# A change to a kernel

A Trainium2 kernel in Tile. Each change is traced through the code before it is run; then its result is given, and at the end why.

## The inputs

From the reference program:

~~~python
D_MODEL = 2048
BATCH = 1
SEQ = 512
DEPTH = 1
N_META = 16
CHUNK = 128
PAD = CHUNK - N_META
A_HEADS = 8
A_DK = 64
A_DV = 2 * A_DK
Q_W = A_HEADS * 2 * A_DK
V_W = A_HEADS * A_DV
D_SSM = D_MODEL
S_HEADDIM = 64
S_HEADS = D_SSM // S_HEADDIM
S_GROUPS = 4
S_HPG = S_HEADS // S_GROUPS
S_STATE = 128
S_CONV = 4
CONV_DIM = D_SSM + 2 * S_GROUPS * S_STATE
SPLIT_SIZES = [Q_W, Q_W, V_W, V_W, D_SSM, CONV_DIM, S_HEADS, D_MODEL, D_MODEL]
P_IN = sum(SPLIT_SIZES)
SPLIT_IDX = [int(v) for v in np.cumsum(SPLIT_SIZES)[:-1]]
EPS = 1e-6
NEG = -1e30
kernel_name = 'hybrid_diffattn_ssd_gated_merge'
_first_inputs = setup_inputs
_narrow_inputs = setup_inputs
~~~

The reference program's inputs, by name, type and shape:

~~~text
x: float32 [1, 512, 2048]
meta: float32 [16, 2048]
norm_g: float32 [1, 2048]
w_in: float32 [1, 2048, 13344]
conv_w: float32 [1, 4, 3072]
conv_b: float32 [1, 3072]
dt_bias: float32 [1, 32]
a_log: float32 [1, 32]
d_skip: float32 [1, 32]
ssm_norm_g: float32 [1, 2048]
lam_q1: float32 [1, 64]
lam_k1: float32 [1, 64]
lam_q2: float32 [1, 64]
lam_k2: float32 [1, 64]
subln_g: float32 [1, 128]
w_br_attn: float32 [1, 1024, 2048]
w_br_ssm: float32 [1, 2048, 2048]
w_out: float32 [1, 2048, 2048]
final_g: float32 [2048]
~~~

## The kernel

This version passes the check below. Parts that the changes do not touch are left out, as marked.

~~~python
from contextlib import ExitStack
import numpy as np
import concourse.bass as bass
import concourse.tile as tile
from concourse import mybir
from concourse._compat import with_exitstack
from concourse.masks import make_identity
F32 = mybir.dt.float32
F32R = mybir.dt.float32r
AF = mybir.ActivationFunctionType
ALU = mybir.AluOpType
PSUM = bass.MemoryType.PSUM
DRAM = bass.MemoryType.DRAM
P = 128
D = 2048
S = 512
M = 16
L = S + M
HL = L // 2
KT = D // P
NT = S // P
OUT = (KT, P, S)
EPS = 1e-6
NH = 8
NG = 4
HPG = 8
LAM_INIT = 0.2
FAR = 1e33
MA_FIRST = 4
C_Q, C_K, C_V, C_G, C_Z, C_X = 0, 1024, 2048, 3072, 4096, 6144
C_B, C_C, C_DT, C_MA, C_MS = 8192, 8704, 9216, 9248, 11296
ORDER = ("P1", "P6", "P7", "P4", "P2", "P3", "P5")
ORDER_FIRST = ("P1", "P2")
ORDER_REST = ("P6", "P7", "P4", "P3", "P5")
K_IN = (list(range(8)), list(range(8, 16)))
K_ATT = ([0, 2, 4, 6], [1, 3, 5, 7])
K_OUT = (list(range(0, KT, 2)), list(range(1, KT, 2)))
K_SSM = ([4 * g + j for g in range(NG) for j in range(2)], [4 * g + 2 + j for g in range(NG) for j in range(2)])
def plan():
    def gate(name, i):
        return (name, i, "S", "in", [({"ma": C_MA, "ms": C_MS, "z": C_Z}[name] + 256 * i, 256)])
    jobs = [("kva", 0, "A", "in", [(C_K, P), (C_V, P)]),
            ("ma", 0, "F", "in", [(C_MA, 256)]), ("dt", 0, "F", "dt", [(0, 32)]),
            ("ma", 1, "F", "in", [(C_MA + 256, 256)])]
    for h in range(NH):
        jobs.append(("kv", h, "S", "in", [(C_K + P * h, P), (C_V + P * h, P)]))
        jobs.append(("qg", h, "S", "in", [(C_Q + P * h, P), (C_G + P * h, P)]))
    jobs += [gate("ma", i) for i in range(2, MA_FIRST)]
    for g in range(NG):
        jobs.append(("bc", g, "S", "in", [(C_B + P * g, P), (C_C + P * g, P)]))
    for j in range(8):
        jobs.append(("xs", j, "S", "in", [(C_X + 256 * j, 256)]))
    rest = [("ma", i) for i in range(MA_FIRST, 8)] + [("ms", i) for i in range(8)]
    for g in range(NG):
        jobs += [gate("z", 2 * g), gate("z", 2 * g + 1)]
        for _ in range((2, 2, 2, 6)[g]):
            jobs.append(gate(*rest.pop(0)))
    for i in range(8):
        jobs.append(("ya", i, "F", "att", [(256 * i, 256)]))
    for i in range(8):
        jobs.append(("ys", i, "S", "ssm", [(256 * i, 256)]))
    for i in range(8):
        jobs.append(("out", i, "F" if i == 0 else "S", "out", [(256 * i, 256)]))
    return jobs
def halves(mat):
    return {"in": K_IN, "att": K_ATT, "ssm": K_SSM, "out": K_OUT}[mat]
def pack_weights(mats):
    out = []
    for _, _, form, mat, cols in plan():
# ... lines 70 to 79 left out
        else:
            if mat == "dt":
                w = np.concatenate([w, np.zeros_like(w)])
            kt = 1024 // w.shape[2]
            out.append(w.reshape(-1, kt, P, w.shape[2]).transpose(0, 2, 1, 3).reshape(-1, P, 1024))
    return np.ascontiguousarray(np.concatenate(out, axis=0))
@with_exitstack
def block_kernel(ctx, tc, t_in, out):
    nc = tc.nc
    act, dve, pool, pe, sp = nc.scalar, nc.vector, nc.gpsimd, nc.tensor, nc.sync
    wd = t_in["w_all"]
    jobs = plan()
    const = ctx.enter_context(tc.tile_pool(name="const", bufs=1))
    wp = ctx.enter_context(tc.tile_pool(name="wp", bufs=1))
    xb = ctx.enter_context(tc.tile_pool(name="xb", bufs=1))
    dram = ctx.enter_context(tc.tile_pool(name="dram", bufs=1, space=DRAM))
    pss = ctx.enter_context(tc.tile_pool(name="pss", bufs=1, space=PSUM))
    def side_ps():
        return pss.tile([P, 512], F32, tag="s", bufs=4, name="s_ps")
    def dense_ps():
        return psd.tile([P, 512], F32, tag="d", bufs=ps_bufs, name="d_ps")
    d_ths = dram.tile([KT, P, S], F32, name="d_ths")
    d_tha = dram.tile([KT, P, S], F32, name="d_tha")
    d_t1 = dram.tile([KT, P, S], F32, name="d_t1")
    d_yg = dram.tile([2, 2, P, 8, 256], F32, name="d_yg")
    d_oa = dram.tile([2, 2, P, 4, 256], F32, name="d_oa")
    d_acs = dram.tile([32, S], F32, name="d_acs")
    d_dt = dram.tile([32, L], F32, name="d_dt")
    d_x = dram.tile([24, P, L], F32, name="d_x")
    d_sz = dram.tile([KT, P, S], F32, name="d_sz")
    tiles_of = []
    n_tiles = 0
    for _, _, form, mat, _ in jobs:
        n = 2 if form == "A" else {"att": 2, "dt": 1}.get(mat, 4)
        tiles_of.append(list(range(n_tiles, n_tiles + n)))
        n_tiles += n
    WB = 5
    wt = {}
    wstate = {"next": 0, "done": 0}
    def pump(most=1 << 30):
        while wstate["next"] < min(wstate["done"] + WB, n_tiles, most):
            i = wstate["next"]
            w = wp.tile([P, 1024], F32, tag="w", bufs=WB, name="w")
            sp.dma_start(w, wd[i])
            wt[i] = w
            wstate["next"] += 1
    def release(n=1):
        wstate["done"] += n
        pump()
    def split(src, n=512):
        h = wp.tile([P, 512], F32R, tag="wh", bufs=5, name="wh")
        l = wp.tile([P, 512], F32R, tag="wl", bufs=5, name="wl")
        act.activation(h[:, :n], src, AF.Copy)
        dve.tensor_tensor(l[:, :n], src, h[:, :n].bitcast(F32), ALU.subtract)
        return h, l
    def padd(dst, a, b):
        pool.tensor_tensor(dst, a, b, ALU.add)
    def psub(dst, a, b):
        pool.tensor_tensor(dst, a, b, ALU.subtract)
    def vsub(dst, a, b):
        dve.tensor_tensor(dst, a, b, ALU.subtract)
    def vadd(dst, a, b):
        dve.tensor_tensor(dst, a, b, ALU.add)
    def pmul(dst, a, b):
        pool.tensor_tensor(dst, a, b, ALU.mult)
    tasks, active = [], []
    pace = {"space": 3, "since": 1 << 30, "max": 3, "steps": 1}
    def run_side():
        pace["since"] += 1
        if tasks and len(active) < pace["max"] and pace["since"] >= pace["space"]:
            active.append(tasks.pop(0))
            pace["since"] = 0
        for g in list(active):
            if next(g, 0) is not None:
                active.remove(g)
    def drain():
        while tasks or active:
            run_side()
    xv = {}
    TOK = {"P1": "B11", "P5": "T1", "P6": "T2", "P7": "T3", "P4": "T4", "P2": "B21", "P3": "B22"}
    parity = [0]
    def strassen(ji, width, lo, dst, fin, end=None, first=None):
        mat = jobs[ji][3]
        kp = 4 if mat == "att" else 8
        nu = kp // 4
        st = {}
        def block(b, u):
            at = {"A11": 0, "A21": 1, "A22": 2, "A12": 3}[b] * nu + u
            return wt[tiles_of[ji][at // 2]][:, (at % 2) * 512:(at % 2 + 1) * 512]
        def ahead(b, u):
            return wt[tiles_of[first][("A11", "A12").index(b)]][:, u * 512:(u + 1) * 512]
        def sums(p, u):
            us = slice(u * 512, (u + 1) * 512)
            pump()
            if p == "P6":
                if u == 0:
                    parity[0] ^= 1
                    for i in range(2):
                        st[("S1", "S2")[i]] = wp.tile([P, 1024], F32, tag=("S", "So")[i ^ parity[0]], bufs=1, name="S")
                vadd(st["S1"][:, us], block("A21", u), block("A22", u))
                vsub(st["S2"][:, us], st["S1"][:, us], block("A11", u))
            elif p == "P7":
                vsub(block("A21", u), block("A11", u), block("A21", u))
            elif p == "P3":
                vsub(block("A12", u), block("A12", u), st["S2"][:, us])
        def prep(p, u, block=block):
            pump()
            if p in ("P5", "P6"):
                return split(st["S1" if p == "P5" else "S2"][:, u * 512:(u + 1) * 512])
            r = split(block({"P1": "A11", "P7": "A21", "P4": "A22", "P2": "A12", "P3": "A12"}[p], u))
            if u == nu - 1:
                release(({"P1": 1, "P2": 1} if block == ahead else {"P7": 2, "P4": 1, "P3": 1}).get(p, 0))
            return r
        def ctile(tag):
            st[tag] = wp.tile([P, HL], F32, tag={"u4": "c1"}.get(tag, tag), bufs=1, name=tag)
            return st[tag][:, :width]
        def place(f, n, a, b=None):
            d = dst(f, n)
            for e, i, j in (d if isinstance(d, list) else [(d, width - d.shape[-1], width)]):
                if b is None:
                    act.activation(e, a[:, i:j], AF.Copy)
                else:
                    vadd(e, a[:, i:j], b[:, i:j])
            return d
        def quadrant(f, n, a, b=None):
            d = place(f, n, a, b)
            later(lambda: fin(f, n, d), 0 if end else 1)
        def post(p, ps):
            a = ps[:, :width]
            if p == "P1":
                act.activation(ctile("c1"), a, AF.Copy)
            elif p == "P6":
                vadd(ctile("u2"), a, st["c1"][:, :width])
                if first is not None:
                    quadrant(0, 0, st["u3"])
            elif p == "P7":
                vadd(ctile("u3"), a, st["u2"][:, :width])
            elif p == "P4":
                quadrant(1, 0, a, st["u3"])
            elif p == "P2":
                if first is not None:
                    vadd(ctile("u3"), a, st["c1"][:, :width])
                else:
                    quadrant(0, 0, a, st["c1"])
            elif p == "P3":
                vadd(ctile("u4"), a, st["u2"][:, :width])
                if end:
                    end(0, 1, st["u4"][:, :width])
                    end(1, 1, st["u3"][:, :width])
            else:
                ds = [place(f, 1, a, st[b]) for f, b in ((1, "u3"), (0, "u4"))]
                for f, d in zip((1, 0), ds):
                    later(lambda f=f, d=d: fin(f, 1, d), 0 if end else 1)
        def mm(p, u, h, l):
            if u == 0:
                st["ps"] = dense_ps()
            ps = st["ps"]
            xh, xl = xv[TOK[p]]
            for k in range(4):
                kk = 4 * u + k
                ks = slice(k * P, (k + 1) * P)
                for i, (a, x) in enumerate(((h, xh), (h, xl), (l, xh))):
                    pe.matmul(ps[:, :width], lhsT=a[:, ks], rhs=x[:, kk, lo:lo + width],
                              start=(kk == 0 and i == 0), stop=(kk == kp - 1 and i == 2))
            if u == nu - 1:
                later(lambda: post(p, ps))
        def unit(p, u, part):
            src = ahead if part is ORDER_FIRST else block
            return (lambda: sums(p, u)), (lambda: prep(p, u, src)), (lambda hl: mm(p, u, *hl))
        for part in (ORDER,) if first is None else (ORDER_FIRST, ORDER_REST):
            for p in part:
                for u in range(nu):
                    yield unit(p, u, part)
    def plain(ji, evac, lo=0, width=256, banks=None):
        mat = jobs[ji][3]
        nc_ = len(tiles_of[ji])
        st = {}
        def prep(c, u):
            pump()
            r = split(wt[tiles_of[ji][c]][:, u * 512:(u + 1) * 512])
            if u == 1:
                release(1)
            return r
        def tok(kk):
            if mat in ("att", "out"):
                return ("B11", "B12") if kk % 2 == 0 else ("B21", "B22"), kk // 2
            return ("B11", "B12") if kk < 8 else ("B21", "B22"), kk % 8
        def mm(c, u, h, l):
            first, last = c == 0 and u == 0, c == nc_ - 1 and u == 1
            if first:
                st["b"] = banks() if banks else [dense_ps() for _ in range(4)]
            for f in range(2):
                for n in range(2):
                    b = st["b"][2 * f + n]
                    for k in range(2):
                        q, ki = tok(4 * c + 2 * u + k)
                        xh, xl = xv[q[n]]
                        cs = slice(k * 2 * P + f * P, k * 2 * P + (f + 1) * P)
                        for i, (a, x) in enumerate(((h, xh), (h, xl), (l, xh))):
                            pe.matmul(b[:, :width], lhsT=a[:, cs], rhs=x[:, ki, lo:lo + width],
                                      start=(first and k == 0 and i == 0), stop=(last and k == 1 and i == 2))
                    if last:
                        evac(f, n, b[:, :width])
        for c in range(nc_):
            for u in range(2):
                yield None, (lambda c=c, u=u: prep(c, u)), (lambda hl, c=c, u=u: mm(c, u, *hl))
    SUMS, LOOK = 2, 3
    summed, waiting, posts = [], [], []
    def later(fn, units=1):
        if units == 0:
            fn()
        else:
            posts.append([units, fn])
    def run_posts():
        due, rest = [], []
        for e in posts:
            e[0] -= 1
            (rest if e[0] >= 0 else due).append(e)
        posts[:] = rest
        for _, fn in due:
            fn()
    def run_unit():
        hl, mm, beside, after = waiting.pop(0)
        mm(hl)
        run_posts()
        if after is not None:
            later(after, 6)
        if beside:
            for _ in range(pace["steps"]):
                run_side()
    def prepare():
        prep, *rest = summed.pop(0)
        waiting.append((prep(), *rest))
        if len(waiting) > LOOK:
            run_unit()
    def dense(units, beside=True, after=None, before=None):
        units = list(units)
        for i, (sums, prep, mm) in enumerate(units):
            if len(summed) >= SUMS:
                prepare()
            if before and i in before:
                before[i]()
            if sums:
                sums()
            summed.append((prep, mm, beside, after if i == len(units) - 1 else None))
    def flush_units():
        while summed:
            prepare()
        while waiting:
            run_unit()
    def flush():
        flush_units()
        while posts:
            run_posts()
    job_at = {(j[0], j[1]): ji for ji, j in enumerate(jobs)}
    def cload(name, shape, pl=None):
        t = (pl or const).tile(shape, F32, name=f"c_{name}")
        sp.dma_start(t, t_in[name])
        return t
    def xslot(pl, tag, shape):
        n = shape[0] * shape[1]
        t = pl.tile([P, 8 * (256 if pl is yp else HL)], F32R, tag=tag, bufs={"x": 8, "y": 6}[tag], name=tag)
        return t[:, :n].rearrange("p (k n) -> p k n", k=shape[0])
    def xsplit(dst, src, ks, eng=dve):
        h, l = dst
        act.activation(h[:, ks], src, AF.Copy)
        eng.tensor_tensor(l[:, ks], src, h[:, ks].bitcast(F32), ALU.subtract)
    gn = cload("norm_g", [P, KT])
    actx = ExitStack()
    yp = None
    ps_bufs = 3
    psd = actx.enter_context(tc.tile_pool(name="psd", bufs=1, space=PSUM))
    pso = actx.enter_context(tc.tile_pool(name="pso", bufs=1, space=PSUM))
    xt = actx.enter_context(tc.tile_pool(name="xt", bufs=1))
    gq = actx.enter_context(tc.tile_pool(name="gq", bufs=2))
    stx = ExitStack()
    st0 = stx.enter_context(tc.tile_pool(name="st0", bufs=1))
    xw = [xslot(xb, "x", (1, D))[:, 0].bitcast(F32) for _ in range(2)]
    xw += [xslot(xt, "y", (1, D))[:, 0].bitcast(F32) for _ in range(2)]
    rb = xslot(xt, "y", (2, HL)).bitcast(F32)
    for v in ("B11", "B22", "B21"):
        xv[v] = tuple(xslot(xb, "x", (8, HL)) for _ in range(2))
    xv["B12"] = tuple(xslot(xt, "y", (8, HL)) for _ in range(2))
    mw = wp.tile([P, 1024], F32, tag="S", bufs=1, name="S")
    quad = {v: st0.tile([P, 8, HL], F32, tag="q" + v, name=f"q_{v}") for v in ("B11", "B12", "B21", "B22")}
    QI = {"B11": 0, "B12": 1, "B22": 2, "B21": 3}
    q11, q12, q22, q21 = (quad[v] for v in ("B11", "B12", "B22", "B21"))
    HK = (slice(0, 4), slice(4, 8))
    def quad_load(v):
        for ks in HK:
            sp.dma_start(quad[v][:, ks], t_in["xT"][QI[v], :, ks])
    def token_load(t):
        sp.dma_start(xw[t], t_in["x"][t * P:(t + 1) * P])
# ... lines 373 to 375 left out
    token_load(1)
    quad_load("B11")
    pump(1)
    quad_load("B21")
    pump(2)
    token_load(2)
    token_load(3)
    quad_load("B12")
    pump(4)
    quad_load("B22")
    lv = st0.tile([P, 4, 64], F32, name="lv")
    sp.dma_start(lv, t_in["lam"])
    gat = cload("subln_g", [P, 1])
    ident = const.tile([P, P], F32, name="ident")
    make_identity(nc, ident)
    ones = const.tile([P, 1], F32, name="ones")
    pool.memset(ones, 1.0)
    mhalf = const.tile([P, 8], F32, name="mhalf")
    pool.memset(mhalf, -0.5)
    r5 = const.tile([P, NT + 1], F32, name="r5")
    ss = const.tile([P, NT + 1, 2], F32, name="ss")
    s5 = const.tile([P, NT + 1], F32, name="s5")
    nlam = const.tile([P, 1], F32, name="nlam")
    ls = const.tile([P, 2], F32, name="ls")
    dve.memset(ss, 0.0)
    MC = 2
    def squares(x, at, col, i):
        act.activation(x, x, AF.Square, accum_out=ss[at, col, i:i + 1])
    def token_scale(n):
# ... lines 405 to 418 left out
        for j in range(2):
            c = 2 * n + j + n
            pe.matmul(ps[:, j * P:(j + 1) * P], lhsT=r5[:, c:c + 1].to_broadcast([P, P]), rhs=ident,
                      start=True, stop=True)
        act.activation(rb[:, n, 8:], ps[:, :2 * P], AF.Copy)
        if n == 0:
            ps = side_ps()
            pe.matmul(ps[:, :M], lhsT=r5[:M, MC:MC + 1].to_broadcast([M, P]), rhs=ident[:M, :M],
                      start=True, stop=True)
            act.activation(rb[:, :, :8], ps[:, :M].rearrange("p (n t) -> p n t", n=2), AF.Copy)
    def raw(v, ks):
        g0, n = 8 * (int(v[1]) - 1), int(v[2]) - 1
        for k in range(ks.start, ks.stop):
            q = quad[v][:, k]
            dve.scalar_tensor_tensor(q, q, gn[:, g0 + k:g0 + k + 1], rb[:, n], ALU.mult, ALU.mult)
        xsplit(xv[v], quad[v][:, ks], ks)
    def x_t(v, d, p, m):
        for ks in HK:
            vsub(d[:, ks], p[:, ks], m[:, ks])
            xsplit(xv[v], d[:, ks], ks)
    def late(v, d, p, m):
        xv[v] = tuple(xslot(*((xb, "x") if v == "T1" else (xt, "y")), (8, HL)) for _ in range(2))
        x_t(v, d, p, m)
    def lam():
        for i in range(2):
            dve.tensor_tensor(lv[:, i, :], lv[:, 2 * i, :], lv[:, 2 * i + 1, :], ALU.mult)
        dve.tensor_reduce(ls, lv[:, 0:2, :], mybir.AxisListType.X, ALU.add)
        act.activation(ls, ls, AF.Exp)
        dve.scalar_tensor_tensor(nlam, ls[:, 1:2], -LAM_INIT, ls[:, 0:1], ALU.add, ALU.subtract)
        dve.tensor_scalar(gat, gat, 0.5 * (1.0 - LAM_INIT), None, ALU.mult)
    def natural(t, n):
        return [(t[:, 8 * n:8 * n + 8], 0, 8), (t[:, M + 256 * n:M + 256 * (n + 1)], 8, HL)]
    def gate_job(name, idx, spill):
        th = {}
        def dst(f, n):
            if f not in th:
                th[f] = gq.tile([P, S], F32, tag="gth", bufs=2, name="gth")
            return th[f][:, 256 * n:256 * (n + 1)]
        def fin(f, n, d):
            def squash():
                act.activation(d, d, AF.Tanh, scale=0.5)
                act.activation(d, d, AF.Copy, scale=0.5, bias=0.5)
                if n == 1:
                    sp.dma_start(spill[2 * idx + f], th[f])
            later(squash, 1)
        return strassen(job_at[name, idx], 256, 8, dst, fin)
    def plain_gate(idx):
        th = {}
        def evac(f, n, b):
            if n == 0:
                th[f] = gq.tile([P, S], F32, tag="gth", bufs=2, name="gth")
            d = th[f][:, 256 * n:256 * (n + 1)]
            if f == 0:
                act.activation(d, b, AF.Tanh, scale=0.5)
            else:
                dve.tensor_copy(d, b)
            def squash():
                if f == 1:
                    act.activation(d, d, AF.Tanh, scale=0.5)
                act.activation(d, d, AF.Copy, scale=0.5, bias=0.5)
                if n == 1:
                    sp.dma_start(d_tha[2 * idx + f], th[f])
            later(squash, 2)
        return list(plain(job_at["ma", idx], evac, 8, 256, lambda: [dense_ps() for _ in range(3)] + [side_ps()]))
    sel = const.tile([P, 32], F32, name="sel")
    padd(sel, ident[:, 0:32], ident[:, 32:64])
    for j in (2, 3):
        padd(sel, sel, ident[:, 32 * j:32 * j + 32])
    dtc = st0.tile([P, L], F32, tag="xh", name="xh")
    def dt_mm(w):
        for n in range(2):
            ps = side_ps()
            for k in range(KT):
                x = quad[(("B11", "B12") if k < 8 else ("B21", "B22"))[n]]
                j = k % 4
                pe.matmul(ps[32 * j:32 * j + 32, :HL], lhsT=w[:, 32 * k:32 * k + 32], rhs=x[:, k % 8],
# ... lines 495 to 497 left out
        def summed():
            for n in range(2):
                ns = slice(HL * n, HL * (n + 1))
                ps = side_ps()
                pe.matmul(ps[:32, :HL], lhsT=sel, rhs=dtc[:, ns], start=True, stop=True)
                act.activation(dtc[:32, ns], ps[:32, :HL], AF.Copy)
                sp.dma_start(d_dt[:, 8 * n:8 * n + 8], dtc[:32, HL * n:HL * n + 8])
                sp.dma_start(d_dt[:, M + 256 * n:M + 256 * (n + 1)], dtc[:32, HL * n + 8:HL * (n + 1)])
        later(summed, 2)
    def kv_job(hd, tiles, first=None):
        def dst(f, n):
            return natural(tiles["vT" if f else "kT"], n)
        return strassen(job_at["kv", hd], HL, 0, dst, lambda f, n, d: None, first=first)
    def dt_tile():
        pump()
        return wt[tiles_of[job_at["dt", 0]][0]]
    kv0 = {}
    kv0_units = list(kv_job(0, kv0, job_at["kva", 0]))
    ma0, ma1 = plain_gate(0), plain_gate(1)
    def begin():
        token_scale(0)
        raw("B11", HK[0])
    def second():
        token_scale(1)
        raw("B12", HK[0])
    dense(kv0_units[:4] + ma0[:5] + [(None, dt_tile, dt_mm)] + ma0[5:] + ma1 + kv0_units[4:8], before={
        0: begin, 1: lambda: raw("B11", HK[1]), 2: lambda: raw("B21", HK[0]), 3: lambda: raw("B21", HK[1]),
        5: second, 7: lambda: raw("B12", HK[1]), 9: lambda: raw("B22", HK[0]), 11: lambda: raw("B22", HK[1]),
        15: lambda: late("T1", q11, q12, q11), 17: lambda: late("T2", q11, q22, q11),
        20: lam, 22: lambda: late("T3", q12, q22, q12)})
    late("T4", q11, q21, q11)
    stx.close()
    atx = ExitStack()
    ab = atx.enter_context(tc.tile_pool(name="att", bufs=2))
    tb = ab.tile([P, 912], F32, tag="tb", bufs=1, name="tb")
    def qg_job(hd, qT, sg):
        def dst(f, n):
            return (sg if f else qT)[:, 256 * n:256 * (n + 1)]
        def fin(f, n, d):
            if f == 1:
                th = ab.tile([P, 256], F32, tag="gt", bufs=2, name="gt")
                act.activation(th, d, AF.Tanh, scale=0.5)
                later(lambda: dve.scalar_tensor_tensor(d, th, 1.0, d, ALU.add, ALU.mult))
        return strassen(job_at["qg", hd], 256, 8, dst, fin)
    def qk_parts(hd, qT, kT, qs, ks, kl):
        lo_, hi_ = slice(0, 64), slice(64, 128)
        scale = -0.125 * 2.0 ** (hd + 1)
        act.activation(qs[lo_, 0], qT[lo_], AF.Copy, scale=scale)
        act.activation(qs[hi_, 1], qT[hi_], AF.Copy, scale=scale)
        yield
        dve.scalar_tensor_tensor(qs[hi_, 0], qT[lo_], scale, qs[lo_, 0].bitcast(F32), ALU.mult, ALU.subtract)
        dve.scalar_tensor_tensor(qs[lo_, 1], qT[hi_], scale, qs[hi_, 1].bitcast(F32), ALU.mult, ALU.subtract)
        act.activation(ks[lo_, 0], kT[lo_], AF.Copy)
        act.activation(ks[hi_, 1], kT[hi_], AF.Copy)
        yield
        dve.tensor_tensor(kl[lo_], kT[lo_], ks[lo_, 0].bitcast(F32), ALU.subtract)
        dve.tensor_tensor(kl[hi_], kT[hi_], ks[hi_, 1].bitcast(F32), ALU.subtract)
        act.activation(ks[hi_, 0], kT[lo_], AF.Copy)
        act.activation(ks[lo_, 1], kT[hi_], AF.Copy)
        yield
    def attn_rows(hd, i, qs, ks, kl, vt, hs):
        slope = 2.0 ** -(hd + 1)
        n = M + (i + 1) * P
        n0 = min(n, 512)
        to = P * (3 - i)
        if i == 0:
            hs["sm"] = ab.tile([P, 2, NT], F32, tag="sm", bufs=2, name="sm")
            hs["o"] = pso.tile([P, NT, P], F32, tag="o", bufs=1, name="o_ps")
        sm, o_ps = hs["sm"], hs["o"]
        mn = ab.tile([P, 4], F32, tag="mn", bufs=3, name="mn")
        pr, pq = [], {}
        def scores(*maps):
            rows = slice(i * P, (i + 1) * P)
            todo = []
            for m in maps:
                pq[m] = [side_ps(), side_ps() if n > n0 else None]
                todo += [(m, ps, a, b) for ps, a, b in ((pq[m][0], 0, max(n0, 256)), (pq[m][1], n0, n))
                         if ps is not None]
            for m, ps, a, b in todo:
                pe.matmul(ps[:, :b - a], lhsT=qs[:, m, rows], rhs=ks[:, m, a:b], start=True, stop=False)
            for m, ps, a, b in todo:
                ms = slice(64 * m, 64 * m + 64)
                pe.matmul(ps[:, :b - a], lhsT=qs[ms, m, rows], rhs=kl[ms, a:b], start=False, stop=True)
        def biased(m):
            s_ = ab.tile([P, L], F32, tag="sc", bufs=SC, name="sc")
            dve.tensor_tensor_reduce(out=s_[:, :n0], in0=pq[m][0][:, :n0], in1=tb[:, to:to + n0], scale=1.0,
                                     scalar=FAR, op0=ALU.add, op1=ALU.min, accum_out=mn[:, m:m + 1])
            if n > n0:
                dve.tensor_tensor_reduce(out=s_[:, n0:n], in0=pq[m][1][:, :n - n0], in1=tb[:, to + n0:to + n], scale=1.0,
                                         scalar=FAR, op0=ALU.add, op1=ALU.min, accum_out=mn[:, 2 + m:3 + m])
            pr.append(s_)
# ... lines 589 to 607 left out
        cc = ab.tile([P, 1], F32, tag="cc", bufs=2, name="cc")
# ... lines 609 to 613 left out
        at = ab.tile([P, 4, P], F32, tag="at", bufs=1, name="at")
        ax = ab.tile([M, P], F32, tag="ax", bufs=1, name="ax")
# ... lines 616 to 628 left out
    def attn_out(hd, sg, hs):
        for _ in range(4):
            yield
        sm, o_ps = hs["sm"], hs["o"]
        ssq = ab.tile([P, NT], F32, tag="ssq", bufs=2, name="ssq")
        r0 = ab.tile([P, NT], F32, tag="r0", bufs=2, name="r0")
        og = ab.tile([P, NT, P], F32, tag="at", bufs=1, name="og")
# ... lines 636 to 654 left out
    def v_tokens(vT, vt):
        ps = side_ps()
        for j in range(4):
            pe.transpose(ps[:, j * P:(j + 1) * P], vT[:, j * P:(j + 1) * P], ident)
        px = side_ps()
        pe.transpose(px[:M, :P], vT[:, 4 * P:], ident)
        yield
        act.activation(vt[:, 0:4, :], ps, AF.Copy)
        act.activation(vt[:M, 4, :], px[:M, :P], AF.Copy)
        yield
    SC = 2
    def head_tasks(hd, qT, kT, vT, vt, sg):
        hs = {}
        qs = ab.tile([P, 2, S], F32R, tag="qs", bufs=1, name="qs")
        ks = ab.tile([P, 2, L], F32R, tag="ks", bufs=1, name="ks")
        kl = ab.tile([P, L], F32R, tag="kl", bufs=1, name="kl")
        tasks.append(v_tokens(vT, vt))
        tasks.append(qk_parts(hd, qT, kT, qs, ks, kl))
        for i in range(NT):
            tasks.append(attn_rows(hd, i, qs, ks, kl, vt, hs))
        tasks.append(attn_out(hd, sg, hs))
    for hd in range(NH):
        qT = ab.tile([P, S], F32, tag="qT", bufs=1, name="qT")
        kT = ab.tile([P, L], F32, tag="kT", bufs=1, name="kT")
        vT = ab.tile([P, L], F32, tag="vT", bufs=1, name="vT")
        vt = ab.tile([P, 5, P], F32, tag="vt", bufs=1, name="vt")
        sg = (ab.tile([P, S], F32, tag="sg", bufs=1, name="sg") if hd % 2 else
              gq.tile([P, S], F32, tag="gth", bufs=2, name="sg"))
# ... lines 683 to 691 left out
        dense(qg_job(hd, qT, sg), after=lambda a=(hd, qT, kT, vT, vt, sg): head_tasks(*a))
# ... lines 693 to 697 left out
    with tc.tile_pool(name="conv", bufs=2) as sb:
# ... lines 699 to 702 left out
        def conv(raw, ft):
            v = sb.tile([P, L], F32, tag="cv", bufs=3, name="cv")
            th = sb.tile([P, L], F32, tag="cth", bufs=2, name="cth")
            def taps():
                for j in (2, 1, 0):
                    dve.scalar_tensor_tensor(v, raw[:, j:j + L], cw[:, ft, j:j + 1], v, ALU.mult, ALU.add)
            def gated():
                dve.scalar_tensor_tensor(v, th, 1.0, v, ALU.add, ALU.mult)
                sp.dma_start(d_x[ft], v)
# ... lines 712 to 715 left out
        def conv_job(ji, fts):
            raws = {}
            def dst(f, n):
                if f not in raws:
                    raws[f] = sb.tile([P, L + 3], F32, tag="raw", bufs=4, name="raw")
                    pool.memset(raws[f][:, 0:3], 0.0)
                return natural(raws[f][:, 3:], n)
            def fin(f, n, d):
                if n == 1:
                    later(lambda: conv(raws[f], fts[f]), f)
            return strassen(ji, HL, 0, dst, fin)
# ... lines 727 to 732 left out
    ssc = sctx.enter_context(tc.tile_pool(name="ssc", bufs=1))
    sb = sctx.enter_context(tc.tile_pool(name="ssd", bufs=2))
    tri = ssc.tile([P, P], F32, name="tri")
# ... lines 736 to 743 left out
    dtx = sb.tile([P, 8 * P], F32, tag="mm", bufs=2, name="mm")[:32, :L]
    sp.dma_start(dtx, d_dt)
    dtk = ssc.tile([P, 5, 32], F32, name="dtk")
    acs = ssc.tile([P, 5, 32], F32, name="acs")
    eac = ssc.tile([P, 5, 32], F32, name="eac")
    dec = ssc.tile([P, 5, 32], F32, name="dec")
    dds = ssc.tile([P, 5, 32], F32, name="dds")
# ... lines 751 to 760 left out
    act.activation(e5, e5, AF.Exp, scale=-1.0)
# ... lines 762 to 789 left out
    acT = sb.tile([P, 8 * P], F32, tag="mm", bufs=2, name="mm")[:32, :S]
    act.activation(acT, ps[:32, :], AF.Copy)
    sp.dma_start(d_acs, acT)
    def z_job(idx):
        th, sz = {}, {}
        def dst(f, n):
            if f not in sz:
                sz[f] = gq.tile([P, S], F32, tag="gth", bufs=2, name="gth")
            return sz[f][:, 256 * n:256 * (n + 1)]
        def fin(f, n, d):
            t = sb.tile([P, 256], F32, tag="zt", bufs=1, name="zt")
            def gated():
                dve.scalar_tensor_tensor(d, t, 1.0, d, ALU.add, ALU.mult)
                if n == 1:
                    sp.dma_start(d_sz[2 * idx + f], sz[f])
            act.activation(t, d, AF.Tanh, scale=0.5)
            later(gated)
        return strassen(job_at["z", idx], 256, 8, dst, fin)
    def ssd_group(g):
        hs = slice(g * HPG, (g + 1) * HPG)
        fs_ = slice(4 * g, 4 * g + 4)
        def bc(ap2):
            return ap2.unsqueeze(2).to_broadcast([ap2.shape[0], HPG, 64])
        def v3(ap2):
            return ap2.rearrange("p (h d) -> p h d", h=HPG)
        def load(c):
# ... lines 816 to 818 left out
            r["x"] = sb.tile([P, 4, P], F32, tag="lx", bufs=2, name="lx")
            r["bc"] = sb.tile([P, 2, P], F32, tag="lb", bufs=2, name="lb")
# ... lines 821 to 823 left out
            if c > 0:
                r["mm"] = sb.tile([P, HPG, P], F32, tag="mm", bufs=2, name="mm")
                sp.dma_start(r["mm"], d_acs[hs, (c - 1) * P:c * P].unsqueeze(0).to_broadcast([P, HPG, P]))
                r["ea"] = sb.tile([P, 4, P], F32, tag="ea", bufs=1, name="ea")
# ... lines 828 to 832 left out
        def chunk(c):
# ... lines 834 to 851 left out
            if c < NT:
                btok = sb.tile([P, P], F32, tag="btok", bufs=1, name="btok")
                act.activation(btok[:n], pb[:n, 0:P], AF.Copy)
            if c > 0:
                cbm = sb.tile([P, P], F32, tag="cbm", bufs=1, name="cbm")
                dve.tensor_tensor(cbm, pb[:, P:2 * P], tri, ALU.mult)
                xdt = sb.tile([P, 512], F32, tag="xdt", bufs=1, name="xdt")
                dve.tensor_tensor(v3(xdt), v3(ps), bc(dtk[:, c, hs]), ALU.mult)
            if c < NT:
                xdd = sb.tile([P, 512], F32, tag="xdd", bufs=1, name="xdd")
# ... lines 862 to 873 left out
            if c > 0:
                gz = sb.tile([P, 4, P], F32, tag="lz", bufs=2, name="lz")
# ... lines 876 to 881 left out
            if c < NT:
                st_ps = side_ps()
                pe.matmul(st_ps, lhsT=btok[:n], rhs=xdd[:n], start=True, stop=True)
                s_new = sb.tile([P, 512], F32, tag="state", bufs=2, name="state")
# ... lines 886 to 889 left out
            if c > 0:
                y = sb.tile([P, 512], F32, tag="y", bufs=1, name="y")
# ... lines 892 to 914 left out
            pq = pso.tile([P, P], F32, tag="o", bufs=1, name="n_ps")
            pe.matmul(pq[:, 0:1], lhsT=y[:, :P], rhs=ones, start=True, stop=True)
            yield
            sq = sb.tile([P, 1], F32, tag="sq", bufs=2, name="sq")
# ... lines 919 to 921 left out
            pr = pso.tile([P, P], F32, tag="o", bufs=1, name="n_ps")
# ... lines 923 to 933 left out
    oq = {}
    def att_quarter(v):
        s_ = xslot(xb, "x", (8, 256))
        xatt[v] = (s_[:, 0:4], s_[:, 4:8])
        for o in (slice(0, 2), slice(2, 4)):
            xsplit(xatt[v], oq[v][:, o], o)
    xatt = {}
    pace["space"] = 10
    order = [j[:2] for j in jobs]
    rest = order[order.index(("z", 0)):order.index(("ya", 0))]
    for name, i in rest[:-1]:
        if name == "z":
            dense(z_job(i), after=(lambda g=i // 2: ssd_group(g)) if i % 2 else None)
        else:
            dense(gate_job(name, i, d_tha if name == "ma" else d_ths))
    drain()
    sctx.close()
    yst = actx.enter_context(tc.tile_pool(name="yst", bufs=1))
    for v, (kh, t) in (("B11", (0, 0)), ("B12", (0, 1)), ("B21", (1, 0)), ("B22", (1, 1))):
        oq[v] = yst.tile([P, 4, 256], F32, name=f"oq{v}")
        sp.dma_start(oq[v], d_oa[kh, t])
    name, i = rest[-1]
    dense(gate_job(name, i, d_ths), before={8 + j: (lambda v=v: att_quarter(v))
                                            for j, v in enumerate(("B11", "B12", "B21", "B22"))})
    flush()
    xv.update(xatt)
    actx.close()
    ps_bufs = 4
    psd = ctx.enter_context(tc.tile_pool(name="psd2", bufs=1, space=PSUM))
    yp = ctx.enter_context(tc.tile_pool(name="yp", bufs=1))
    gp = ctx.enter_context(tc.tile_pool(name="gp", bufs=2))
    def mtile(name):
        return yp.tile([P, 8, 256], F32, tag="m", bufs=4, name=name)
    def ya_job(idx):
        t = {}
        def evac(f, n, b):
            if n == 0:
                t[f] = gp.tile([P, S], F32, tag=("cth", "cv")[idx % 2], bufs=2, name="cth")
                sp.dma_start(t[f], d_tha[2 * idx + f])
            d = t[f][:, 256 * n:256 * (n + 1)]
            dve.tensor_tensor(d, b, d, ALU.mult)
            if n == 1:
                sp.dma_start(d_t1[2 * idx + f], t[f])
        return plain(job_at["ya", idx], evac)
    def ys_job(idx, mq):
        t = {}
        def dst(f, n):
            if f not in t:
                t[f] = (gp.tile([P, S], F32, tag="cth", bufs=2, name="cth"),
                        gp.tile([P, S], F32, tag="cv", bufs=2, name="cv"))
                sp.dma_start(t[f][0], d_ths[2 * idx + f])
                sp.dma_start(t[f][1], d_t1[2 * idx + f])
            return mq[f, n][:, idx]
        def fin(f, n, d):
            ns = slice(256 * n, 256 * (n + 1))
            pmul(d, d, t[f][0][:, ns])
            vadd(d, d, t[f][1][:, ns])
        return strassen(job_at["ys", idx], 256, 0, dst, fin)
    xy = {v: tuple(xslot(yp, "y", (8, 256)) for _ in range(2)) for v in ("B11", "T1", "T2")}
    def ssm_operands():
        parts = [slice(0, 4), slice(4, 8)]
        qs = []
        for kh, t in ((0, 0), (0, 1), (1, 1), (1, 0)):
            qs.append(mtile("yq"))
            for o in parts:
                sp.dma_start(qs[-1][:, o], d_yg[kh, t][:, o])
                yield
        y11, y12, y22, y21 = qs
        for v, d, (p, m) in (("B11", y11, (None, None)), ("T1", y11, (y12, y11)), ("T2", y11, (y22, y11)),
                             ("T3", y12, (y22, y12)), ("T4", y11, (y21, y11)), ("B21", y21, (None, None)),
                             ("B22", y22, (None, None))):
            if v not in xy:
                xy[v] = tuple(xslot(xb, "x", (8, 256)) for _ in range(2))
            for o in parts:
                if p is not None:
                    (psub if v in ("T3", "T2") else vsub)(d[:, o], p[:, o], m[:, o])
                xsplit(xy[v], d[:, o], o)
                yield
    prep_ys = ssm_operands()
    tasks.append(prep_ys)
    for i in range(8):
        dense(ya_job(i))
    flush()
    drain()
    xv.update(xy)
    mq = {fn: mtile(f"mq{fn[0]}{fn[1]}") for fn in ((1, 1), (1, 0), (0, 0), (0, 1))}
    m11, m12, m21, m22 = mq[0, 0], mq[0, 1], mq[1, 0], mq[1, 1]
    xo = {}
    def out_operand(v, *parts):
        if v not in xo:
            xo[v] = tuple(xslot(yp, "y", (8, 256)) if v in ("B11", "B12", "B21", "T4") else xslot(xb, "x", (8, 256))
                          for _ in range(2))
        d, p, m = {"B11": (m11, None, None), "B12": (m12, None, None), "B21": (m21, None, None),
                   "B22": (m22, None, None), "T1": (m11, m12, m11), "T2": (m11, m22, m11),
                   "T3": (m12, m22, m12), "T4": (m11, m21, m11)}[v]
        for o in parts:
            if p is not None:
                (psub if v in ("T2", "T3") else vsub)(d[:, o], p[:, o], m[:, o])
            xsplit(xo[v], d[:, o], o, pool if v == "B22" and o.start == 0 and p is None else dve)
    QV = ("B11", "B12", "B21", "B22")
    early = {7 + 2 * j: (lambda v=v: out_operand(v, slice(0, 3), slice(3, 6))) for j, v in enumerate(QV)}
    for i in range(8):
        dense(ys_job(i, mq), before=early if i == 7 else None)
    flush()
    for v in QV:
        out_operand(v, slice(6, 8))
    xv.update(xo)
    def late_operand(v):
        out_operand(v, slice(0, 4), slice(4, 8))
        xv[v] = xo[v]
    fg = cload("final_g", [P, KT], gp)
    sqa = gp.tile([P, 2, 256], F32, tag="cv", bufs=2, name="sqa")
    sqs = gp.tile([P, 2, 256], F32, tag="cv", bufs=2, name="sqs")
    pool.memset(sqa, 0.0)
    res = []
    def out_job(idx):
        xr = []
        for f in range(2):
            xr.append(gp.tile([P, 2, 256], F32, tag="cth", bufs=2, name="xr"))
# ... lines 1053 to 1055 left out
        def dst(f, n):
            if len(res) <= idx // 2:
                res.append(yp.tile([P, 4, S], F32, tag="m", bufs=4, name="res"))
            return res[-1][:, 2 * (idx % 2) + f, 256 * n:256 * (n + 1)]
        add = vadd if idx == 7 else padd
        def finish(f, n, d, at=1):
            ft = 2 * idx + f
            sq = sqs[:, (f + n) % 2]
            def summed():
                add(sqa[:, n], sqa[:, n], sq)
                act.activation(d, d, AF.Copy, scale=fg[:, ft:ft + 1])
                if idx == 7 and f == 0:
                    final(n)
            later(lambda: act.activation(sq, d, AF.Square), at if idx < 7 else 0)
            later(summed, at + 1 if idx < 7 else 0)
        def residual(f, n, d):
            add(d, d, xr[f][:, n])
        def fin(f, n, d):
            if idx < 7 or n == 0:
                residual(f, n, d)
            later(lambda: finish(f, n, d), 0 if idx == 7 else 1)
        def evac(f, n, b):
            d = dst(f, n)
            vadd(d, b, xr[f][:, n])
            finish(f, n, d, 1 + 2 * f)
# ... lines 1081 to 1083 left out
    def final(n):
        fr = gp.tile([P, 2], F32, tag="fr", bufs=2, name="fr")
        rf = (gp if n == 0 else wp).tile([P, HL], F32, tag=("rf", "c1")[n], bufs=1, name="rf")[:, :256]
# ... lines 1087 to 1095 left out
        act.activation(rf, pb[:, :256], AF.Copy)
        def scale(q, a, b, eng):
            r = res[q][:, a:b, 256 * n:256 * (n + 1)]
            eng.tensor_tensor(r, r, rf.unsqueeze(1).to_broadcast([P, b - a, 256]), ALU.mult)
            sp.dma_start(out[4 * q + a:4 * q + b, :, 256 * n:256 * (n + 1)].rearrange("f p t -> p f t"), r)
# ... lines 1101 to 1109 left out
    early = {0: {0: "T1", 2: "T2", 4: "T3"}, 1: {1: "T4"}}
    for i in range(8):
        dense(out_job(i), before={k: (lambda v=v: late_operand(v)) for k, v in early.get(i, {}).items()})
# ... lines 1113 to 1139 left out
def kernel(**inputs):
# ... lines 1141 to 1144 left out
    for name, a in _laid_out(inputs).items():
        arrays[f"in_{name}"] = a
        t_in[name] = nc.dram_tensor(f"in_{name}", a.shape, mybir.dt.from_np(a.dtype), kind="ExternalInput").ap()
    out = nc.dram_tensor("out_0", OUT, F32, kind="ExternalOutput").ap()
# ... lines 1149 to 1153 left out
~~~

## The check

Each version is built for the chip and then run in the instruction-level simulator with its race detector on. The run must end, and the outputs must be finite and agree with the reference within bounds. A version can fail by a data race, a semaphore race, a deadlock, NaN or inf, wrong values, a read of memory that it has not written, or a refusal by the build. The simulator fills memory that was never written with NaN and refuses most reads of bytes that still belong to an earlier tile. Tile gives a tile its slot at its first write; tiles of one tag take their slots in the order in which the code first writes them, while other ready work may be reordered; a deadlock over slots is found when the kernel is built. The race detector takes semaphore waits and drains, with what follows from them, as order. Queue order serves between TensorE's matmuls and transposes, except in the row-tile case below; on another engine it does not order a compute instruction's write after an earlier compute instruction's read, whatever the distance. It also counts as data races, when nothing orders them, two engines on one PSUM bank and 32-partition quadrant, reads included; two matmuls from different row tiles of one tiling mode into one bank and quadrant; and two Pool instructions in which different Q7 cores both read or both write the same 16 partitions, the cores being counted from each operand's start partition. A wait on an engine's compute instruction covers its earlier compute instructions. Most reads of SBUF or PSUM bytes last written under another tensor's name are refused, padding included.

## Change 1, to the kernel above

~~~diff
--- before.py
+++ after.py
@@ -32,6 +32,7 @@
 ORDER = ("P1", "P6", "P7", "P4", "P2", "P3", "P5")
 ORDER_FIRST = ("P1", "P2")
 ORDER_REST = ("P6", "P7", "P4", "P3", "P5")
+ORDER_LAST = ("P1", "P2", "P6", "P7", "P4", "P3", "P5")
 K_IN = (list(range(8)), list(range(8, 16)))
 K_ATT = ([0, 2, 4, 6], [1, 3, 5, 7])
 K_OUT = (list(range(0, KT, 2)), list(range(1, KT, 2)))
@@ -83,10 +84,23 @@
             kt = 1024 // w.shape[2]
             out.append(w.reshape(-1, kt, P, w.shape[2]).transpose(0, 2, 1, 3).reshape(-1, P, 1024))
     return np.ascontiguousarray(np.concatenate(out, axis=0))
+class InOrder:
+    def __init__(self, tc, engine):
+        self.tc, self.engine, self.last = tc, engine, None
+    def __getattr__(self, name):
+        op = getattr(self.engine, name)
+        def issue(*args, **kw):
+            r = op(*args, **kw)
+            if self.last is not None:
+                self.tc.add_manual_dep(r.ins, self.last, mybir.DependencyInfo(
+                    mybir.DependencyClass.NoSync, mybir.DependencyReason.DATA), reason="in order")
+            self.last = r.ins.name
+            return r
+        return issue
 @with_exitstack
 def block_kernel(ctx, tc, t_in, out):
     nc = tc.nc
-    act, dve, pool, pe, sp = nc.scalar, nc.vector, nc.gpsimd, nc.tensor, nc.sync
+    act, dve, pool, pe, sp = (InOrder(tc, nc.scalar), InOrder(tc, nc.vector), InOrder(tc, nc.gpsimd), InOrder(tc, nc.tensor), InOrder(tc, nc.sync))
     wd = t_in["w_all"]
     jobs = plan()
     const = ctx.enter_context(tc.tile_pool(name="const", bufs=1))
@@ -158,7 +172,7 @@
     xv = {}
     TOK = {"P1": "B11", "P5": "T1", "P6": "T2", "P7": "T3", "P4": "T4", "P2": "B21", "P3": "B22"}
     parity = [0]
-    def strassen(ji, width, lo, dst, fin, end=None, first=None):
+    def strassen(ji, width, lo, dst, fin, end=None, first=None, order=ORDER):
         mat = jobs[ji][3]
         kp = 4 if mat == "att" else 8
         nu = kp // 4
@@ -229,7 +243,7 @@
             else:
                 ds = [place(f, 1, a, st[b]) for f, b in ((1, "u3"), (0, "u4"))]
                 for f, d in zip((1, 0), ds):
-                    later(lambda f=f, d=d: fin(f, 1, d), 0 if end else 1)
+                    later(lambda f=f, d=d: fin(f, 1, d), 0 if end else 3 - 2 * f)
         def mm(p, u, h, l):
             if u == 0:
                 st["ps"] = dense_ps()
@@ -246,7 +260,7 @@
         def unit(p, u, part):
             src = ahead if part is ORDER_FIRST else block
             return (lambda: sums(p, u)), (lambda: prep(p, u, src)), (lambda hl: mm(p, u, *hl))
-        for part in (ORDER,) if first is None else (ORDER_FIRST, ORDER_REST):
+        for part in (order,) if first is None else (ORDER_FIRST, ORDER_REST):
             for p in part:
                 for u in range(nu):
                     yield unit(p, u, part)
@@ -303,7 +317,7 @@
         mm(hl)
         run_posts()
         if after is not None:
-            later(after, 6)
+            later(after, 4)
         if beside:
             for _ in range(pace["steps"]):
                 run_side()
@@ -357,7 +371,7 @@
     xw = [xslot(xb, "x", (1, D))[:, 0].bitcast(F32) for _ in range(2)]
     xw += [xslot(xt, "y", (1, D))[:, 0].bitcast(F32) for _ in range(2)]
     rb = xslot(xt, "y", (2, HL)).bitcast(F32)
-    for v in ("B11", "B22", "B21"):
+    for v in ("B11", "B21", "B22"):
         xv[v] = tuple(xslot(xb, "x", (8, HL)) for _ in range(2))
     xv["B12"] = tuple(xslot(xt, "y", (8, HL)) for _ in range(2))
     mw = wp.tile([P, 1024], F32, tag="S", bufs=1, name="S")
@@ -448,7 +462,7 @@
         dve.tensor_scalar(gat, gat, 0.5 * (1.0 - LAM_INIT), None, ALU.mult)
     def natural(t, n):
         return [(t[:, 8 * n:8 * n + 8], 0, 8), (t[:, M + 256 * n:M + 256 * (n + 1)], 8, HL)]
-    def gate_job(name, idx, spill):
+    def gate_job(name, idx, spill, order=ORDER):
         th = {}
         def dst(f, n):
             if f not in th:
@@ -461,7 +475,7 @@
                 if n == 1:
                     sp.dma_start(spill[2 * idx + f], th[f])
             later(squash, 1)
-        return strassen(job_at[name, idx], 256, 8, dst, fin)
+        return strassen(job_at[name, idx], 256, 8, dst, fin, order=order)
     def plain_gate(idx):
         th = {}
         def evac(f, n, b):
@@ -542,18 +556,18 @@
     def qk_parts(hd, qT, kT, qs, ks, kl):
         lo_, hi_ = slice(0, 64), slice(64, 128)
         scale = -0.125 * 2.0 ** (hd + 1)
+        act.activation(ks[lo_, 0], kT[lo_], AF.Copy)
+        act.activation(ks[hi_, 1], kT[hi_], AF.Copy)
         act.activation(qs[lo_, 0], qT[lo_], AF.Copy, scale=scale)
         act.activation(qs[hi_, 1], qT[hi_], AF.Copy, scale=scale)
-        yield
-        dve.scalar_tensor_tensor(qs[hi_, 0], qT[lo_], scale, qs[lo_, 0].bitcast(F32), ALU.mult, ALU.subtract)
-        dve.scalar_tensor_tensor(qs[lo_, 1], qT[hi_], scale, qs[hi_, 1].bitcast(F32), ALU.mult, ALU.subtract)
-        act.activation(ks[lo_, 0], kT[lo_], AF.Copy)
-        act.activation(ks[hi_, 1], kT[hi_], AF.Copy)
         yield
         dve.tensor_tensor(kl[lo_], kT[lo_], ks[lo_, 0].bitcast(F32), ALU.subtract)
         dve.tensor_tensor(kl[hi_], kT[hi_], ks[hi_, 1].bitcast(F32), ALU.subtract)
         act.activation(ks[hi_, 0], kT[lo_], AF.Copy)
         act.activation(ks[lo_, 1], kT[hi_], AF.Copy)
+        yield
+        dve.scalar_tensor_tensor(qs[hi_, 0], qT[lo_], scale, qs[lo_, 0].bitcast(F32), ALU.mult, ALU.subtract)
+        dve.scalar_tensor_tensor(qs[lo_, 1], qT[hi_], scale, qs[hi_, 1].bitcast(F32), ALU.mult, ALU.subtract)
         yield
     def attn_rows(hd, i, qs, ks, kl, vt, hs):
         slope = 2.0 ** -(hd + 1)
@@ -953,7 +967,7 @@
         oq[v] = yst.tile([P, 4, 256], F32, name=f"oq{v}")
         sp.dma_start(oq[v], d_oa[kh, t])
     name, i = rest[-1]
-    dense(gate_job(name, i, d_ths), before={8 + j: (lambda v=v: att_quarter(v))
+    dense(gate_job(name, i, d_ths, ORDER_LAST), before={8 + j: (lambda v=v: att_quarter(v))
                                             for j, v in enumerate(("B11", "B12", "B21", "B22"))})
     flush()
     xv.update(xatt)
~~~

### Trace

1. Hunks in diff order.
- `ORDER_LAST` is a new tuple that places P2 right after P1.
- `InOrder` wraps an engine. Each call adds a NoSync edge from the new instruction to the previous one issued through that wrapper. All five handles become wrappers.
- `strassen` takes `order`, and its loop uses `(order,)`.
- In the P5 branch, `fin(f, 1, d)` is delayed by `3 - 2 * f`: 1 unit for f=1, 3 for f=0.
- `later(after, 6)` becomes 4.
- The `x` tiles of B21 and B22 swap creation order.
- `gate_job` passes `order` on.
- `qk_parts` moves the kT reads ahead of the qs residuals.
- The last gate job uses `ORDER_LAST`.

2. What does `InOrder` change in kind? Tile's scheduler could previously move ready work past an instruction whose tile had no slot. Now every act instruction waits for the act instruction traced before it, and likewise on the other engines. The test becomes: when a first write needs a slot, are the readers that must free it already traced? If not, and if they depend on later work of the same engine, a cycle exists.

3. Timing of the dense pipeline. At loop index i, `prepare()` preps unit i-2, and since `len(waiting) > LOOK` means four waiting, it runs the mm of unit i-5. A `post` runs in the next unit's `run_posts`. A `later(fn, n)` with n of at least 1 made inside `run_posts` runs n+1 units afterwards.

4. `ORDER_LAST` arithmetic. P2 reads block A12 before `sums("P3")` overwrites it: P2 is units 2 and 3, P3 is units 10 and 11. c1 is written at P1's post and read at P2's and P6's; u4 takes its slot only at P3's post. Releases remain P7:2, P4:1, P3:1 in tile order 0 to 3. The values stay right.

5. `att_quarter` at i=8 to 11 needs four `x` slots. At i=8 mm 0 to 3 are traced, so the B11 and B21 pairs have had their last readers. Four slots become free from work already traced. The tiles xw0, xw1, B11, B21, B22 fill the 8 slots, and T1 reuses the xw pair. This place closes under step 2.

6. `gth` with bufs=2 around the last job. Call the previous job's final P5 unit -1. fin f=1 runs at unit 2 and its squash at 4; fin f=0 runs at 4 and its squash at 6. P2's post at unit 4 writes a new `th[0]`. In that unit's list the f=1 squash stands before that post, so its spill is already traced. P4's post comes at unit 10, after the f=0 spill. No cycle.

7. `zt` with bufs=1 in `z_job`. At unit 4, fin f=0 issues the Tanh into a new t just before gated f=1 is traced on dve. Nothing else on dve stands between them, and gated needs only the older Tanh, so the stall resolves. `after` also runs at unit 4, while the f=0 spill into `d_sz` comes at 6. gz is created only under `if c > 0`; its load and the task layout of `ssd_group` are left out, so no conclusion is drawn there.

8. Attention. `after` at unit 4 starts `v_tokens`, and with space 3 `qk_parts` starts at unit 7 if a place is free. kT is read at units 7 and 8, and the next head's kT is written at P2's post, unit 10. vT is read at 4 and rewritten at 8. These hold. The sc and at rotation lies in lines left out of `attn_rows`.

9. The ya phase, with the side task `ssm_operands`. Live `x` tiles are the four of `xatt`. The task takes `x` pairs for T3, T4, B21 and B22, since `if v not in xy` allocates from xb. T3 and T4 fill the remaining four of 8 slots, so B21 needs an `xatt` slot.
Its steps: 8 loads, then two each for B11, T1, T2, T3, T4, so B21 is step 19. `since` is past 10 after the 14 units of the last gate job, so at the default one step per unit this is ya unit 18 of 32 (a hidden line could alter `pace`).
Are the `xatt` readers traced by then? `tok` alternates on `kk % 2`, and each unit has k=0 and 1, so every ya unit through unit 31 reads all four `xatt` tiles.

10. Following it: `act.activation(h[:, ks], src, AF.Copy)` for B21 waits for a slot held until unit 31's matmul. That matmul needs `split` of unit 31, whose `act.activation(h[:, :n], ...)` is traced later. The new act edge puts that split behind the blocked activation. The cycle is activation, slot, matmul, split, activation. Without the edge the splits could be scheduled ahead.

11. Does the same happen in a place independent of `pace`? In ys job 7, `early` calls `out_operand` at i=7, 9, 11, 13. Pool yp tag `y` has 6 slots, filled by xy B11, T1, T2. At i=7 xo B11 takes xy B11's pair (mm 0 to 2 traced). xo B12 at i=9 can take T2's pair (P6, units 2 and 3).
At i=11 xo B21 needs two more, and only xy T1's pair is left. T1 feeds P5, units 12 and 13. Their preps come at index 14 and 15 (in the flush), and their act splits are traced after xo B21's activation. The same cycle closes, from printed lines alone.

12. Could the edge be weaker than assumed? `add_manual_dep(r.ins, self.last, ...)` gives the later instruction a dependency on the earlier one. NoSync drops the semaphore, since the queue orders issue; it does not drop the scheduling constraint. ScalarE's queue is strict FIFO, as the Trainium skill's PSUM page states, so issue order there cannot be overtaken either.

13. Weighing. The reorderings in steps 4 to 8 hold as far as printed, and no numeric fault appears. The cycles of steps 10 and 11 do not depend on engine timing: slots run out while their last readers are forced behind the waiting write. The scheduler should find no instruction to place in the ya phase, or at the latest in the last ys job. The forecast is a deadlock over slots, reported during the build.

Verdict before the run: it deadlocks (chance of passing: 5 in 100).

### Result

The version deadlocked.

~~~text
DeadlockException: Deadlock detected!
Tile x_18191 (needed by I-18193, InstActivation from kernel.py::93) is waiting for a slot of tag 'x' (without tag= or offset=, a tile's tag is its name) of pool 'xb' (bufs=8); all of that tag's slots are held by x_17290, x_17321, x_17342, x_17372, x_18045, x_18046, x_18125, x_18126.
Tile d_ps_18241 (needed by I-18245, InstMatmult from kernel.py::93) is waiting for a slot of tag 'd' of pool 'psd2' (bufs=4); all of that tag's slots are held by d_ps_18097, d_ps_18098, d_ps_18099, d_ps_18100.
If the tiles on a line above must be live at the same time, raise bufs= for their tag or give some of them another tag.
  line 1163, in kernel: with tile.TileContext(nc, schedule_with_timeline_sim=True) as tc:
~~~

## Trying a fix

Steps 9 and 10 found it: `x_18191` is B21's first operand, `x_17290` to `x_17372` are `xatt`, the other four holders T3 and T4; `d_ps_18241` waits behind the same cycle. Step 11's tag `y` slip needs mending too, keeping `InOrder` whole.

~~~diff
--- before.py
+++ after.py
@@ -1017,4 +1017,6 @@
                              ("T3", y12, (y22, y12)), ("T4", y11, (y21, y11)), ("B21", y21, (None, None)),
                              ("B22", y22, (None, None))):
+            while v == "B21" and not ya_done:
+                yield
             if v not in xy:
                 xy[v] = tuple(xslot(xb, "x", (8, 256)) for _ in range(2))
@@ -1024,4 +1026,5 @@
                 xsplit(xy[v], d[:, o], o)
                 yield
+    ya_done = []
     prep_ys = ssm_operands()
     tasks.append(prep_ys)
@@ -1029,4 +1032,5 @@
         dense(ya_job(i))
     flush()
+    ya_done.append(True)
     drain()
     xv.update(xy)
@@ -1036,5 +1040,5 @@
     def out_operand(v, *parts):
         if v not in xo:
-            xo[v] = tuple(xslot(yp, "y", (8, 256)) if v in ("B11", "B12", "B21", "T4") else xslot(xb, "x", (8, 256))
+            xo[v] = tuple(xslot(yp, "y", (8, 256)) if v in ("B11", "B12", "T1", "T4") else xslot(xb, "x", (8, 256))
                           for _ in range(2))
         d, p, m = {"B11": (m11, None, None), "B12": (m12, None, None), "B21": (m21, None, None),
~~~

B21 and B22 now take `xatt`'s slots in `drain()`, after every ya matmul is traced. In ys job 7, xo B21 takes T3's `x` pair and B22 takes T4's; xo T1 takes xy T1's `y` pair after the flush. Tag `x` then needs exactly eight, and T4 still reuses B12's `y` pair after unit 7, whose split is already traced. Left-out lines of the out phase, and races hidden by the failed build, remain the risk. Chance of passing: 72 in 100.

The patched version passed the check.

The run confirms that both hunks together build and pass the check; the patched version was not run on a chip. The `ya_done` hunk cures the fault that the message reported. The `xo` hunk had no run alone, so step 11's cycle and its cure are unproven by test. `InOrder` stays whole. Given up is tracing B21's and B22's operand steps beside the ya jobs. The printed lines show no further place to mend.

## Why change 1 failed

`InOrder.issue` ties each instruction to the one traced before it on that engine, so one that waits for a slot holds back all later ones there.

The reported cycle also has another route than the one through a later weight split. B21's DVE subtract needs the blocked activation. The ya evacuation `dve.tensor_tensor(d, b, d, ALU.mult)` is traced after that subtract, so the four `d` banks stay full and the next job's first matmul gets none.

The kernel before the change had the same allocation without these edges, so evacuations and splits could go first.

On a chip. The build stops while the instructions are being ordered, so no program exists and nothing reaches a chip.

The trace in hindsight. Steps 9 and 10 decided it, and they hold. The doubt about `pace` is settled, likely, by the ids: a ya unit issues 2·2·2·3 = 24 matmuls, and after d_ps_18100 the ids 18101 to 18124 leave x_18125 (T4) right after unit 16's matmuls. B21 two units later is unit 18, as forecast.

Step 10's cycle through a later split is real, but the trace missed the other route in the message, through the DVE evacuation and the `d` banks.

Step 11's cycle in ys job 7 follows from printed lines but was not run by itself, since the build stopped earlier. The patched version moves B21 to a tag whose readers are already traced. Steps 7 and 8 leaned partly on left-out lines.

To carry over. When a change pins each engine to trace order, check at every first write into a full tag whether the last readers of some slot are already traced. Readers traced later are still safe if neither they nor anything that they depend on is held behind the waiting write, on its own engine or on an engine stalled behind it. Step 7's `zt` is of that safe kind.
